# A change to a kernel

A Trainium2 kernel in raw Bass. Each change is traced through the code before it is run; then its result is given, and at the end why.

## The inputs

From the reference program:

~~~python
D_MODEL = 1024
BATCH = 1
SEQ = 512
DEPTH = 1
D_MIX = D_MODEL
GLA_HEADS = 4
GLA_DV = D_MIX // 2 // GLA_HEADS
GLA_DK = GLA_DV // 2
GLA_LOWRANK = 16
GLA_TAU = 16.0
GLA_CHUNK = 64
SWA_HEADS = 8
SWA_KV_HEADS = 2
SWA_HD = (D_MIX - GLA_HEADS * GLA_DV) // SWA_HEADS
SWA_WINDOW = 128
D_FF = 2816
CONV_K = 3
EPS = 1e-6
GLA_Q = GLA_HEADS * GLA_DK
GLA_K = GLA_HEADS * GLA_DK
GLA_V = GLA_HEADS * GLA_DV
GLA_R = GLA_HEADS * GLA_DV
SWA_Q = SWA_HEADS * SWA_HD
SWA_K = SWA_KV_HEADS * SWA_HD
SWA_V = SWA_KV_HEADS * SWA_HD
SPLITS = (GLA_Q, GLA_K, GLA_V, GLA_R, GLA_LOWRANK, SWA_Q, SWA_K, SWA_V)
P_IN = sum(SPLITS)
DEPTH_2 = 2
HEAD_DIM = 64
FOX_HEADS = 8
NSA_HEADS = 8
NSA_KV_GROUPS = 2
NSA_GROUP_SIZE = NSA_HEADS // NSA_KV_GROUPS
CMP_BLOCK = 32
CMP_STRIDE = 16
SLC_BLOCK = 64
N_SELECT = 16
WINDOW = 512
Q_BLOCK = 128
POOL_WINDOWS = (2, 4, 8, 16)
POOL_GROUP = D_MODEL // len(POOL_WINDOWS)
FFN_HIDDEN = -(-8 * D_MODEL // (3 * 256)) * 256
RMS_EPS = 1e-6
BIG = 1e30
def setup_inputs(seed=0):
    out = dict(first_inputs(seed))
    for name, value in second_inputs(seed + 1).items():
        if name != "x":
            out[name + "_2"] = value
    return out
def setup_inputs(seed=0):
    import zlib
    import numpy as np
    out = dict(_drawn_inputs(seed))
    spreads = {}
    factors = {'b_alpha': 2.935,
     'gla_norm': 5.276,
     'q_norm': 8.0,
     'k_norm': 8.0,
     'sinks': 33.816,
     'ffn_norm': 3.578,
     'conv_b': 3.412,
     'nsa_cmp_pe_2': 6.157,
     'pool_scale_2': 3.695}
    for name, (base, spread) in spreads.items():
        noise = np.random.default_rng([zlib.crc32(name.encode()), seed]).standard_normal(out[name].shape)
        drawn = base * np.exp(spread * noise) if base else spread * noise
        out[name] = __import__('jax').numpy.asarray(drawn.astype(out[name].dtype))
    for name, factor in factors.items():
        out[name] = (out[name] * factor).astype(out[name].dtype)
    return out
~~~

## The kernel

This version passes the check below. Parts that the changes do not touch are left out, as marked.

~~~python
import numpy as np
import concourse.bass as bass
from concourse import mybir
from contextlib import ExitStack
P = 128
S = 512
D = 1024
KD = D // P
FF = 2816
KF = FF // P
WU = 8
EPS = 1e-6
HD = 64
# ... lines 14 to 19 left out
SLOPE = [2.0 ** -(h + 1) for h in range(NHEADS)]
NPOOL, MAXW = 4, 16
GW = D // NPOOL
RAW, SPL = 4, 2
PHASES = [("in_a", 19), ("out_a", 8), ("up_a", 44), ("down_a", 22), ("in_b", 23), ("out_b", 8),
          ("up_b0", 44), ("down_b0", 22), ("pool", 2), ("up_b1", 44), ("down_b1", 22)]
FIRST, COUNT, ORDER = {}, {}, [p[0] for p in PHASES]
_n = 0
for _name, _c in PHASES:
    FIRST[_name], COUNT[_name] = _n, _c
# ... lines 30 to 39 left out
DOWN_END = {(KF * (m + 1) - 1) // WU: m for m in range(KD)}
DOWN_INNER = [m for m in range(KD) if KF * (m + 1) % WU]
DOWN_BASE = {"down_a": 0, "down_b0": len(DOWN_INNER), "down_b1": 2 * len(DOWN_INNER)}
FLOW = [("norm", 0), ("gemm", "in_a"), ("mix_a", 0), ("gemm", "out_a"), ("norm", 1), ("gemm", "up_a"),
        ("gemm", "down_a"), ("norm", 2), ("gemm", "in_b"), ("mix_b", 0), ("gemm", "out_b"), ("post", 3),
        ("norm", 4), ("gemm", "up_b0"), ("gemm", "down_b0"), ("post", 5), ("norm", 6), ("gemm", "pool"),
        ("post", 7), ("norm", 8), ("gemm", "up_b1"), ("gemm", "down_b1"), ("post", 9)]
# ... lines 47 to 56 stand in the diff
                  ("g10", 8), ("g11", 8), ("g12", 8), ("g13", 8), ("pool_scale", 8), ("b_alpha", 2),
                  ("gla_norm", 1), ("q_norm", 1), ("k_norm", 1), ("b_f", 1)]:
    VEC[_name] = _c
    _c += _w
NVEC = _c
def build(nc, xT, vecs, conv, sinks, w_alpha2, pe, cmp_w1, cmp_w2, weights, yT, flow=FLOW):
# ... lines 63 to 65 left out
    n_units = FIRST[names[-1]] + COUNT[names[-1]]
    has_b = "in_b" in names
    ctx = ExitStack()
    with ctx:
        def sb(name, shape, dt=f32, where=ctx):
            return where.enter_context(nc.sbuf_tensor(name, shape, dt))
        def sem(name):
            return ctx.enter_context(nc.semaphore(name))
        raw = [sb(f"raw{i}", [P, WU * P]) for i in range(RAW)]
        whi = [sb(f"whi{i}", [P, WU * P], f32r) for i in range(SPL)]
        wlo = [sb(f"wlo{i}", [P, WU * P], f32r) for i in range(SPL)]
        x = sb("x", [P, KD * S])
        hhi = sb("hhi", [P, KD * S], f32r)
        hlo = sb("hlo", [P, KD * S], f32r)
        rstd = sb("rstd", [P, S])
        sq = sb("sq", [P, 3, S])
        sumsq = sq[:, 2, :]
        ident = sb("ident", [P, P])
        ones = sb("ones", [P, P])
# ... lines 85 to 88 left out
        ffn = ExitStack()
        ahi = sb("ahi", [P, KF * S], f32r, ffn)
        alo = sb("alo", [P, KF * S], f32r, ffn)
# ... lines 92 to 96 left out
        tmp.close()
        mt = sb("mt", [P, KD * S], f32, ffn)
# ... lines 99 to 104 stand in the diff
        aT = sb("aT", [P, 4 * S], f32, early)
        zsq = sb("zsq", [P, 4 * S], f32, early)
# ... lines 107 to 176 left out
        ps = ctx.enter_context(nc.psum_tensor("ps", [P, 8, S], f32))
        raw_ready = [sem(f"raw_ready{i}") for i in range(RAW)]
        hi_done, lo_done, unit_done = sem("hi_done"), sem("lo_done"), sem("unit_done")
        down_done = sem("down_done")
        evac = {p: sem(f"evac_{p}") for p in names}
        sq_ready, sq_used = sem("sq_ready"), sem("sq_used")
        sq_base = {p: 8 * k for k, p in enumerate(STREAMED.values())}
        zeroed = sem("zeroed")
        hid = {k: sem("hidden_" + k) for k in ("tap2", "tap1", "tap0", "silu", "prod", "ahi", "alo")}
        pair_base = {"up_a": 0, "up_b0": KF, "up_b1": 2 * KF}
        ms_ready, rstd_ln, rstd_ready = sem("ms_ready"), sem("rstd_ln"), sem("rstd_ready")
# ... lines 188 to 193 stand in the diff
        A = {k: sem("a_" + k) for k in (
            "svT", "svT_c", "nsq", "nms", "nln", "nrstd", "nq", "bias", "zero", "logit", "logit_b", "lsig",
            "decay", "rest", "eb", "enb", "ed", "qe", "ke", "kd", "kdT_c", "masked", "gvT_c", "st", "oc",
            "misc", "s", "m", "p", "rec", "scaled", "t", "tc", "pv", "sig", "og", "ohi", "olo")}
        B = {}
        if has_b:
            B = {k: sem("b_" + k) for k in (
                "gt", "gx", "gate", "forget", "fz_act", "pe", "hid", "gelu", "kcv", "cm_hi",
# ... lines 202 to 221 stand in the diff
        def units(eng, first, last, peel, step):
            for u in range(first, min(peel, last)):
                step(u, 0)
            first = max(first, peel)
            loops = (last - first) // 4
            if loops >= 2:
                with eng.Fori(0, loops) as i:
                    for u in range(first, first + 4):
                        step(u, i)
                first += 4 * loops
            for u in range(first, last):
                step(u, 0)
        def tile(buf, t):
            return buf[:, bass.ds(t * S, S)]
        def col(name, t=0):
# ... lines 237 to 242 stand in the diff
                   "sq2", "gv2", "sq3", "gv3", "gr0", "gr1", "gr2", "gr3"]
        ROW_A = {"sk": ZSK, "sv": ZSV, "lr": ZLR}
        ROW_A |= {f"{k}{t}": z + t for k, z, c in (("gk", ZGK, 2), ("gq", ZGQ, 2), ("gv", ZGV, 4), ("gr", ZGR, 4))
                  for t in range(c)}
        SOURCE_A = {name: row + 4 for name, row in ROW_A.items()} | {f"sq{t}": t for t in range(4)}
        UNIT_A = {name: u for u, name in enumerate(UNITS_A)}
        ALONE = {"in_a": 6, "in_b": 8}
# ... lines 250 to 260 left out
            return tile(zsq, int(name[2])) if name[:2] == "sq" else tile(za, ROW_A[name])
# ... lines 262 to 292 left out
        SOURCE = {"gt": 0, "q": 1, "kc": 5, "vc": 6, "ks": 7, "vs": 8, "kw": 9, "vw": 10}
# ... lines 294 to 354 left out
        FILLS = []
# ... lines 356 to 375 left out
        def _(sp):
# ... lines 377 to 382 left out
            def head_pair(t, n):
                first, c = SOURCE["q"] + 2 * (t % 2), HD * (t // 2)
                sp.dma_start(raw[n % RAW][:, :].rearrange("p (j a c) -> p j a c", a=2, c=HD),
                             weights["in_b"][first:first + 2, :, :].rearrange("a p (j c) -> p j a c", c=P)
                             [:, :, :, c:c + HD]).then_inc(raw_ready[n % RAW], 16)
            def source(p, u):
                return SOURCE[UNITS_B[u]] if p == "in_b" else SOURCE_A[UNITS_A[u]] if p == "in_a" else u
            for p in names:
                n0 = FIRST[p]
                def load(u, i, p=p, n0=n0):
                    n = n0 + u
                    if n >= RAW:
                        sp.wait_ge(lo_done, n - RAW + 1 + 4 * i)
                    if p == "in_b" and UNITS_B[u][0] == "q":
                        head_pair(int(UNITS_B[u][1]), n)
                    else:
                        for first, end, t, c in pieces(p, source(p, u)):
                            sp.dma_start(raw[n % RAW][:, first * P:end * P],
                                         weights[p][bass.ds(t + 4 * i, 1), :, c * P:(c + end - first) * P]
                                         .rearrange("a p c -> (a p) c")).then_inc(raw_ready[n % RAW], 16)
                    for (name, h), after in SWAPS if p in ("in_b", "out_b") else []:
                        if after == n - mix_unit:
                            swap(name, h)
                    if n == 0:
                        for m in range(1, KD, 2):
# ... lines 408 to 414 stand in the diff
        def _(pool):
            pool.dma_start(convw[:, :], conv).then_inc(ld_vec, 16)
# ... lines 417 to 443 left out
            if "in_a" in names:
                for k in range(1, len(PAIRS_A) + 1):
                    w = P * min(PAIRS_A[k - 1][1] + 1, 2)
                    pool.wait_ge(A["rec"], k)
                    for s in (2 * k - 2, 2 * k - 1):
                        part = pA[:, s % 6, 2 * P - w:2 * P]
                        pool.tensor_scalar(part, part, fcA[:, s:s + 1], invc[:, 0:1], ALU.mult, ALU.mult
                                           ).then_inc(A["scaled"], 1)
            if has_b:
# ... lines 453 to 477 left out
                for k in range(STEPS_B):
                    for s in (2 * k - 2, 2 * k - 1) if 0 <= k - 1 < NPAIR else []:
# ... lines 480 to 485 left out
                        else:
                            c = HD * b + 32 + 3 * (2 * t + hh) + (1 if kind == "slc" else 2)
                            pool.tensor_scalar(ptile(s)[:, 0:w], ptile(s)[:, 0:w], fcB[:, s:s + 1], gates[:, c:c + 1],
                                               ALU.mult, ALU.mult).then_inc(B["scaled"], 1)
                    for t in range(4):
                        if k == nsa_at(t) + 1:
                            pool.wait_ge(B["cmp"], 5 * t + 1)
                            pool.tensor_tensor(pg, pg, over_keys(cst[:, 0:8]), ALU.subtract).then_inc(B["cmp_pool"], 1)
                        if k == nsa_at(t) + 3:
                            pool.wait_ge(B["cmp"], 5 * t + 5)
                            pool.tensor_tensor(pg, pg, over_keys(cst[:, 8:16]), ALU.mult).then_inc(B["cmp_pool"], 1)
                    for u in finished_at("in_b", k):
                        n = mix_unit + u + 2
                        pool.wait_ge(hi_done, n + 1)
# ... lines 500 to 505 stand in the diff
                    w = 2 << g
                    pair = band[:, 2 * g:2 * g + 2, :]
                    fill(pool.memset(pair, 1.0 / w))
                    fill(pool.tensor_copy(band[:, 2 * g + 1, 0:w - 1], invc[:, 0:w - 1]))
                    fill(select(pair, [[0, 2], [-1, P + MAXW]], w - 1, 1, ALU.is_ge, 0.0))
                fill(select(band[:, :, :], [[0, 2 * NPOOL], [1, P + MAXW]], 0, -1, ALU.is_ge, 0.0))
# ... lines 512 to 524 stand in the diff
                    return
                if p[:2] == "up":
                    if u % 2:
                        hidden(p, u, i)
                elif p[:4] == "down":
                    if u in DOWN_END:
                        m = DOWN_END[u]
                        if m in DOWN_INNER:
                            act.wait_ge(down_done, DOWN_BASE[p] + DOWN_INNER.index(m) + 1)
                        else:
                            act.wait_ge(unit_done, n + 1)
                        normalized(p, m, m % 4, None)
                elif p[:3] == "out":
                    act.wait_ge(unit_done, n + 1)
                    normalized(p, u, out_bank(p, u), None)
            def normalized(p, m, bank, scale):
                if p in XMODE:
                    act.wait_ge(evac[p], m + 1)
                if m >= 2:
                    act.wait_ge(sq_used, sq_base[p] + m - 1)
# ... lines 545 to 551 stand in the diff
            def hidden(p, u, i):
                k, f, fi = hid, u // 2, 2 * i
                done = pair_base[p] + f + fi
                if f >= 1 or p != "up_a":
                    act.wait_ge(k["prod"], done)
                if p == "up_a":
                    for s in range(2):
                        c = f + s * KF
                        act.wait_ge(evac[p], u + s + 4 * i)
                        act.activation(cvt[:, s, :], pre[:, s, :], ACT.Identity,
                                       bias=convw[:, bass.ds(3 * 2 * KF + c + fi, 1)],
                                       scale=convw[:, bass.ds(2 * 2 * KF + c + fi, 1)]).then_inc(k["tap2"], 1)
                    act.wait_ge(k["tap0"], 2 * f + 1 + 2 * fi)
                    act.activation(sil[:, :], cvt[:, 0, :], ACT.Silu).then_inc(k["silu"], 1)
                else:
                    act.wait_ge(evac[p], u + 4 * i)
                    act.activation(sil[:, :], pre[:, 0, :], ACT.Silu).then_inc(k["silu"], 1)
                act.wait_ge(k["prod"], done + 1)
                act.activation(tile(ahi, f + fi), gated[:, :], ACT.Copy).then_inc(k["ahi"], 1)
            def gemm(p):
                n0, count = FIRST[p], ALONE.get(p, COUNT[p])
                if p[:2] == "up":
                    act.preload_act_table(ACT.Silu)
                if p[:4] == "down":
                    act.preload_act_table_set(LN_EXP)
# ... lines 577 to 588 stand in the diff
                    split_hi(n, 0)
            def statistics(e):
# ... lines 591 to 598 stand in the diff
                    elif e in BOUNDARY:
                        act.wait_ge(x_done, 8 * POSTS.index(e - 1) + m + 1)
                    if m == 0 and e == 0:
                        act.wait_ge(ld_gain, 16)
                    act.activation(tile(hhi, m), tile(x, m), ACT.Copy, scale=col(GAIN[e], m)).then_inc(h_hi, 1)
                    if e in BOUNDARY:
# ... lines 605 to 612 stand in the diff
                    act.wait_ge(ms_ready, e + 1)
                    act.activation(rcol[:, :], ps[:, BANK_TOK, 0:NB], ACT.Ln, bias=epsc[:, 0:1]).then_inc(rstd_ln, 1)
                    act.wait_ge(rstd_ln, e + 1)
                    act.activation(rcol[:, :], rcol[:, :], ACT.Exp, scale=-0.5).then_inc(rstd_ready, 1)
                    return
                statistics(e)
            def mix_a():
                p = "in_a"
                def squared(i):
# ... lines 622 to 624 left out
                    act.wait_ge(evac[p], UNIT_A[name] + 1)
                    act.activation(sq[:, i % 2, :], arow(name), ACT.Square).then_inc(A["nsq"], 1)
                def rooted(i, bank):
# ... lines 628 to 630 left out
                    scale = 1.0 if i < 5 else float(D // P)
# ... lines 632 to 634 left out
                    act.activation(rst2[:, i % 2, :], rst2[:, i % 2, :], ACT.Exp, scale=-0.5).then_inc(A["nrstd"], 1)
# ... lines 636 to 663 left out
                for k in range(STEPS_A):
# ... lines 665 to 673 left out
                    for s in (2 * k, 2 * k + 1) if k < len(PAIRS_A) else []:
                        w = P * min(PAIRS_A[k][1] + 1, 2)
                        part = pA[:, s % 6, 2 * P - w:2 * P + 1]
# ... lines 677 to 711 left out
            def mix_b():
# ... lines 713 to 765 left out
                for k in range(STEPS_B):
# ... lines 767 to 796 left out
                    for kind, t, h in misc_at(k):
# ... lines 798 to 806 left out
                        if kind == "nc":
                            if t:
                                act.wait_ge(B["m"], 2 * (fox_at(t - 1) + 4))
                            act.activation(ncb[:, h, :], ps[:, 7, :], ACT.Copy, scale=-8.0).then_inc(B["misc_free"], 1)
                    for j, m in enumerate(OUT_ORDER):
                        if SPLIT_AT[j] == k:
                            act.wait_ge(unit_done, FIRST[p] + COUNT[p])
                            act.wait_ge(B["on"], out_added(m))
                            act.activation(tile(hhi, m), tile(outf, m), ACT.Copy).then_inc(B["ohi"], 1)
                    for u in finished_at(p, k):
                        beside(p, u)
            def pool_layer():
                p = "pool"
                act.wait_ge(rstd_ready, RSTD_OF[p] + 1)
                for g in range(NPOOL):
                    if g % 2:
                        act.wait_ge(unit_done, FIRST[p] + g // 2 + 1)
                    else:
                        act.wait_ge(B["z"], g // 2 + 1)
                    for b in range(ACT_Z[g]):
                        act.activation(zt[:, b, g * GW:g * GW + GW], ps[:, Z_BANK[g][b // 2], (b % 2) * GW:(b % 2) * GW + GW],
                                       ACT.Copy, scale=rcol[:, b:b + 1]).then_inc(B["zc_act"], 1)
# ... lines 829 to 836 stand in the diff
            act.preload_act_table_set(LN_EXP)
            act.wait_ge(const_0, 1)
            for kind, what in flow:
                if kind == "norm":
                    if what == 0:
                        split_hi(0, 0)
# ... lines 843 to 847 left out
                elif kind == "post":
                    statistics(what)
                elif kind == "mix_a":
                    mix_a()
                elif kind == "mix_b":
                    mix_b()
        @block.vector
# ... lines 855 to 861 stand in the diff
                if m >= 1:
                    dve.wait_ge(sq_used, sq_base[p] + m)
                dve.tensor_tensor(sumsq[:, :], sumsq[:, :], sq[:, m % 2, :], ALU.add).then_inc(sq_used, 1)
            def residual(p, m, bank):
                if p in XMODE:
                    dve.tensor_tensor(tile(x, m), ps[:, bank, :], tile(x, m), ALU.add).then_inc(evac[p], 1)
# ... lines 868 to 870 left out
            def evacuate(p, u, i):
                n = FIRST[p] + u
                if p[:2] == "in":
                    if u == 0:
                        dve.wait_ge(rstd_ready, RSTD_OF[p] + 1)
                    if p == "in_b":
                        row_free(u)
                    dve.wait_ge(unit_done, n + 1 + 4 * i)
                    bank = unit_bank(p, u)
                    out = arow(UNITS_A[u]) if p == "in_a" else zrow(UNITS_B[u])
                    dve.tensor_tensor(out, ps[:, bank, :], rstd[:, :], ALU.mult).then_inc(evac[p], 1)
                elif p[:2] == "up":
                    hidden(p, u, i)
                elif p[:4] == "down":
                    if u in DOWN_END:
                        m = DOWN_END[u]
                        if m in DOWN_INNER:
                            dve.wait_ge(down_done, DOWN_BASE[p] + DOWN_INNER.index(m) + 1)
                        else:
                            dve.wait_ge(unit_done, n + 1)
                        residual(p, m, m % 4)
                elif p[:3] == "out":
                    dve.wait_ge(unit_done, n + 1)
                    residual(p, u, out_bank(p, u))
# ... lines 895 to 910 left out
            def hidden(p, u, i):
# ... lines 912 to 938 left out
                else:
                    dve.wait_ge(evac[p], u + 1 + 4 * i)
                    other = pre[:, 1, :]
                dve.wait_ge(k["silu"], done + 1)
                if f >= 1 or p != "up_a":
                    dve.wait_ge(k["alo"], done)
                dve.tensor_tensor(gated[:, :], other, sil[:, :], ALU.mult).then_inc(k["prod"], 1)
                dve.wait_ge(k["ahi"], done + 1)
                dve.tensor_tensor(tile(alo, f + fi), gated[:, :], tile(ahi, f + fi).bitcast(f32),
                                  ALU.subtract).then_inc(k["alo"], 1)
            def gemm(p):
                n0, count = FIRST[p], ALONE.get(p, COUNT[p])
                if p in sq_base:
                    clear_sum(p)
# ... lines 953 to 964 stand in the diff
                dve.wait_ge(zeroed, sorted(STREAMED).index(e) + 1)
            def beside(p, u):
                evacuate(p, u, 0)
                n = FIRST[p] + u + 2
                if n < n_units:
                    split_lo(n, 0)
            def norm(e):
                if e == 0:
                    dve.wait_ge(ld_gain, 16)
                if e - 1 not in POSTS and e != 2:
                    for m in range(KD):
                        lower(e, 8 * APPLIED.index(e), m)
                if e == 0:
                    split_lo(1, 0)
            def lower(e, base, m):
                dve.wait_ge(h_hi, base + m + 1)
                dve.scalar_tensor_tensor(out=tile(hlo, m), in0=tile(x, m), scalar=col(GAIN[e], m),
                                         in1=tile(hhi, m).bitcast(f32), op0=ALU.mult, op1=ALU.subtract
# ... lines 983 to 1001 stand in the diff
                    name = NORMS[i]
                    out = tile(za, ZGV + name) if i >= 5 else arow(name)
# ... lines 1004 to 1007 left out
                    else:
                        dve.wait_ge(evac[p], UNIT_A[name] + 1)
                    dve.scalar_tensor_tensor(out=out, in0=out, scalar=col(gain), in1=rst2[:, i % 2, :],
                                             op0=ALU.mult, op1=ALU.mult).then_inc(A["nq"], 1)
# ... lines 1012 to 1021 left out
                dve.scalar_tensor_tensor(out=la[:, :], in0=la[:, :], scalar=0.0, in1=eb[:, :], op0=ALU.min,
                                         op1=ALU.subtract).then_inc(A["decay"], 1)
# ... lines 1024 to 1107 left out
            def mix_b():
# ... lines 1109 to 1127 left out
                for kv in range(2):
                    zt = zrow(("kc", "vc")[kv])
                    dve.wait_ge(evac[p], UNIT[("kc", "vc")[kv]] + 1)
                    for part in (1, 0):
                        out = zt if part == 0 else kvp[:, kv, :]
                        add = cpe[:, 32 * kv + 16 * part:32 * kv + 16 * part + 16]
# ... lines 1134 to 1175 left out
                for k in range(STEPS_B):
# ... lines 1177 to 1180 left out
                    if k < NPAIR:
                        for s in (2 * k, 2 * k + 1):
                            kind, t, hh, b = item(s)
                            w = P * (b + 1)
                            if kind == "fox":
                                dve.wait_ge(B["misc_free"], MISC_NO["nc", t, hh] + 1)
                                bias, scale = ncb[:, hh, 0:w], -0.125
                            else:
                                bias, scale = distB[:, S - w:S], -0.125 * SLOPE[2 * t + hh]
# ... lines 1190 to 1192 left out
                            dve.tensor_tensor_reduce(out=ptile(s)[:, 0:w], in0=ps[:, s % 2, 0:w], in1=bias,
                                                     scale=scale, scalar=3e38, op0=ALU.add, op1=ALU.min,
# ... lines 1195 to 1204 left out
                    for o, (last, kind, t, c) in enumerate(FILLS):
                        if last + 4 == k:
                            dve.wait_ge(B["half"], o + 1)
                            part, rest = ps[0:HD, 4 + o % 2, :], sq[0:HD, o % 2, :]
# ... lines 1209 to 1256 left out
            def pool_layer():
# ... lines 1258 to 1260 left out
                dve.tensor_tensor(gscale[:, :], vec[:, VEC["pool_scale"]:VEC["pool_scale"] + KD],
                                  vec[:, VEC[GAIN[7]]:VEC[GAIN[7]] + KD], ALU.mult).then_inc(B["gscale"], 1)
                dve.wait_ge(rstd_ready, RSTD_OF[p] + 1)
                for g in range(NPOOL):
                    if g % 2:
# ... lines 1266 to 1279 stand in the diff
                        split_lo(0, 0)
                    norm(what)
                elif what == "pool":
                    pool_layer()
                elif kind == "gemm":
                    gemm(what)
                elif kind == "post":
                    post(what)
                elif kind == "mix_a":
                    mix_a()
                elif kind == "mix_b":
# ... lines 1291 to 1298 stand in the diff
            def operand_ready(p, k):
                if p in RSTD_OF:
                    pe_.wait_ge(h_lo, 8 * list(RSTD_OF).index(p) + k + 1)
                else:
                    pe_.wait_ge(A["olo"] if p == "out_a" else B["olo"], k + 1)
            def block_mm(p, u, j, bank, first, last):
# ... lines 1305 to 1311 stand in the diff
                    if j == 0:
                        pe_.wait_ge(lo_done, FIRST[p] + u + 1)
                        if unit_bank(p, u) < 4:
                            pe_.wait_ge(evac[p], u - 3)
                        elif unit_bank(p, u - 1) == 6:
                            pe_.wait_ge(evac[p], u)
                    last = block_mm(p, u, j, unit_bank(p, u), j == 0, j == 7)
                    if j == 7:
                        last.then_inc(unit_done, 1)
            def gemm(p):
                n0 = FIRST[p]
# ... lines 1323 to 1329 stand in the diff
                            pe_.wait_ge(hid["alo"], pair_base[up] + KF - 1)
                        for j in range(WU):
                            m, r = (WU * u + j) // KF, (WU * u + j) % KF
                            if r == 0 and m >= 4:
# ... lines 1334 to 1340 stand in the diff
                        return
                    if u >= 4:
                        pe_.wait_ge(evac[p], u - 3 + 4 * i)
                    e = RSTD_OF.get(p)
                    order = {"out_a": [4, 5, 6, 7, 0, 1, 2, 3], "out_b": OUT_ORDER}.get(p, range(KD))
                    for k, j in enumerate(order):
                        if u < 2 and k < EARLY.get(p, 0):
# ... lines 1348 to 1350 left out
                        last = block_mm(p, u, j, out_bank(p, u), k == 0, k == KD - 1)
                        if u == 0 and e in BOUNDARY:
# ... lines 1353 to 1364 stand in the diff
                    pe_.matmul(ps[:, BANK_MS, :], ones[:, :], sumsq[:, :], start=True, stop=True).then_inc(ms_ready, 1)
                    return
                for m in range(KD):
                    squares(e, m)
            def squares(e, m):
                if e == 0 and m == 0:
                    pe_.wait_ge(const_0, 1)
                pe_.wait_ge(bsq_ready, 8 * BOUNDARY.index(e) + m + 1)
# ... lines 1373 to 1378 left out
                last.then_inc(ms_ready if m == KD - 1 else bsq_used, 1)
            def mix_a():
                p = "in_a"
                def mean(i, bank):
# ... lines 1383 to 1507 left out
            def mix_b():
# ... lines 1509 to 1579 left out
                def products(k):
                    kind, t, c = PAIRS[k]
                    o = fill_of(k)
                    bank, end = 4 + o % 2, FILLS[o][0]
                    first = k == (FILLS[o - 1][0] + 1 if o else 0)
# ... lines 1585 to 1658 left out
            def pool_layer():
                p, e = "pool", RSTD_OF["pool"]
                def linear(g, blocks=range(NB)):
                    n = FIRST[p] + g // 2
                    pe_.wait_ge(lo_done, n + 1)
                    for b in blocks:
                        out = ps[:, Z_BANK[g][b // 2], (b % 2) * GW:(b % 2) * GW + GW]
                        for k in range(2):
# ... lines 1667 to 1669 left out
                            hi, lo = [h[:, m * S + b * P:m * S + b * P + P] for h in (hhi, hlo)]
# ... lines 1671 to 1673 left out
                    if NB - 1 in blocks:
                        last.then_inc(unit_done if g % 2 else B["z"], 1)
# ... lines 1676 to 1682 left out
                pe_.wait_ge(B["zc_act"], ACT_Z[0])
                linear(3, [2, 3])
                pe_.wait_ge(B["band"], 1)
                for m in range(KD):
                    g = m // 2
# ... lines 1688 to 1694 stand in the diff
                                          band[:, 2 * g + (b == 0), 0:P], start=b == 0, stop=False)
                    for b in range(1, NB):
                        c = b * P
                        last = pe_.matmul(ps[:, MEAN_BANK[m], c:c + MAXW], zt[:, b - 1, m * P:m * P + P],
                                          band[:, 2 * g, P:P + MAXW], start=False, stop=b == NB - 1)
                    last.then_inc(B["mean"], 1)
# ... lines 1701 to 1724 left out
def arrays_of(i):
# ... lines 1726 to 1728 left out
    gq, gk, gv, gr, glr, sq, sk, sv = [w[:, c[k]:c[k + 1]] for k in range(8)]
# ... lines 1730 to 1740 left out
    in_b = np.concatenate([gt, _pairs(nq, 1), kc, vc, ks, vs, kw, vw, fv, fq, fk], 1)
# ... lines 1742 to 1747 left out
        "in_b": _tiles(in_b, 23), "out_b": _tiles(out_b, 8),
# ... lines 1749 to 1772 left out
def program(nc, arrays, flow=FLOW):
# ... lines 1774 to 1787 left out
~~~

## The check

Each version is built for the chip and then run in the instruction-level simulator with its race detector on. The run must end, and the outputs must be finite and agree with the reference within bounds. A version can fail by a data race, a semaphore race, a deadlock, NaN or inf, wrong values, a read of memory that it has not written, or a refusal by the build. The simulator fills memory that was never written with NaN and refuses most reads of bytes that still belong to an earlier tile.

## Change 1, to the kernel above

~~~diff
--- before.py
+++ after.py
@@ -47,10 +47,13 @@
 GAIN = {0: "mix_norm", 1: "ffn_norm", 2: "g00", 3: "g01", 4: "g02", 5: "g03", 6: "g10", 7: "g11",
         8: "g12", 9: "g13"}
 STREAMED = {1: "out_a", 2: "down_a", 3: "out_b", 5: "down_b0", 7: "pool", 9: "down_b1"}
-BOUNDARY = [0, 4, 6, 8]
+BOUNDARY = [0, 6]
+RAMP = [4, 8]
+AHEAD = 3
 APPLIED = [0, 1, 2, 4, 6, 8]
 POSTS = [3, 5, 7, 9]
 XMODE = ("out_a", "down_a")
+EXTRA = {FIRST[p] + u: u for p in ("up_b0", "up_b1") for u in range(AHEAD)}
 VEC = {}
 _c = 0
 for _name, _w in [("mix_norm", 8), ("ffn_norm", 8), ("g00", 8), ("g01", 8), ("g02", 8), ("g03", 8),
@@ -99,6 +102,7 @@
         band = sb("band", [P, 2 * NPOOL, P + MAXW], f32, ffn)
         gscale = sb("gscale", [P, KD], f32, ffn)
         rcol = sb("rcol", [P, NB], f32, ffn)
+        hx = sb("hx", [P, 2, S], f32, ffn)
         ffn.close()
         ma = ExitStack()
         early = ExitStack()
@@ -188,6 +192,8 @@
         bsq_ready, bsq_used = sem("bsq_ready"), sem("bsq_used")
         h_hi, h_lo = sem("h_hi"), sem("h_lo")
         post_done, x_done = sem("post_done"), sem("x_done")
+        hx_ready, ramp_sq, ramp_sum = sem("hx_ready"), sem("ramp_sq"), sem("ramp_sum")
+        last_scaled, last_sum, last_added = sem("last_scaled"), sem("last_sum"), sem("last_added")
         ld_x, ld_gain, ld_vec, ld_cmp = [sem(f"ld_x{m}") for m in range(KD)], sem("ld_gain"), sem("ld_vec"), sem("ld_cmp")
         filled, const_0, const_a, const_b = sem("filled"), sem("const_0"), sem("const_a"), sem("const_b")
         stored = sem("stored")
@@ -202,20 +208,24 @@
                 "cm_lo", "vt", "v_hi", "v_lo", "conv_hi", "conv_lo", "const_r",
                 "misc", "misc_free", "cmp", "cmp_pool", "cexp", "ct_hi", "ct_lo", "nc",
                 "s", "m", "p", "fac", "scaled", "t", "hi", "lo", "pv", "half", "on", "ohi", "olo",
-                "band", "gscale", "z", "zc_act", "zc_dve", "mean")}
+                "band", "gscale", "mcopy", "z", "zc_act", "zc_dve", "mean")}
             SWAP = {k: sem("swap_" + k) for k in ("ks", "kw", "fk0", "fk1")}
         BANK_MS = 4
+        BANK_RSTD, BANKS_T = 7, (5, 6)
+        LAST = 9
+        ON_POOL = [0, 2, 4]
+        ON_DVE = [m for m in range(KD) if m not in ON_POOL]
         LN_EXP = "natural_log_exp_and_others"
         RSTD_OF = {"in_a": 0, "up_a": 1, "in_b": 2, "up_b0": 4, "pool": 6, "up_b1": 8}
         BANK_TOK = 7
         Z_BANK = [(0, 1), (2, 3), (5, 6), (4, 0)]
         MEAN_BANK = [1, 7, 2, 3, 5, 6, 7, 1]
-        COPIED = 2
+        DVE_COPIES = 4
         ACT_Z = [2, 2, 2, 0]
         def z_before(counts, g):
             return sum(counts[0:g + 1])
         if flow[-1][0] == "post":
-            final_sem, final_count = x_done, 8 * (POSTS.index(flow[-1][1]) + 1)
+            final_sem, final_count = None, 0
         else:
             final_sem, final_count = evac[names[-1]], 8
         mix_unit = FIRST["in_b"]
@@ -237,6 +247,10 @@
             return vec[:, VEC[name] + t:VEC[name] + t + 1]
         def peel_of(p):
             return COUNT[p] if p[:4] == "down" else 4
+        def whigh(n):
+            return ahi[:, (16 + 2 * EXTRA[n]) * S:(18 + 2 * EXTRA[n]) * S] if n in EXTRA else whi[n % SPL][:, :]
+        def wlow(n):
+            return alo[:, (16 + 2 * EXTRA[n]) * S:(18 + 2 * EXTRA[n]) * S] if n in EXTRA else wlo[n % SPL][:, :]
         PAIRS_A = [(t, b) for t in range(4) for b in range(NB)]
         ZSK, ZSV, ZLR, ZGK, ZGQ, ZGV, ZGR = 0, 1, 2, 3, 5, 7, 11
         UNITS_A = ["sk", "sq0", "sv", "lr", "gk0", "gk1", "gq0", "gq1", "sq1", "gv0", "gv1",
@@ -408,7 +422,12 @@
                             sp.dma_start(x[:, m * S:m * S + S], xT[:, m * S:m * S + S]).then_inc(ld_x[m], 16)
                 units(sp, 0, COUNT[p], COUNT[p] if p[:2] == "in" else peel_of(p), load)
             for m in range(KD):
-                sp.wait_ge(final_sem, final_count - KD + m + 1)
+                if final_sem is not None:
+                    sp.wait_ge(final_sem, final_count - KD + m + 1)
+                elif m in ON_POOL:
+                    sp.wait_ge(last_added, ON_POOL.index(m) + 1)
+                else:
+                    sp.wait_ge(last_sum, ON_DVE.index(m) + 1)
                 sp.dma_start(yT[:, m * S:m * S + S], x[:, m * S:m * S + S]).then_inc(stored, 16)
             sp.wait_ge(stored, 16 * KD)
         @block.gpsimd
@@ -500,6 +519,15 @@
                         pool.wait_ge(lo_done, n)
                         pool.tensor_tensor(wlo[n % SPL][:, :], raw[n % RAW][:, :], whi[n % SPL][:, :].bitcast(f32),
                                            ALU.subtract).then_inc(lo_done, 1)
+            def lower(e):
+                base = 8 * APPLIED.index(e)
+                for m in range(KD):
+                    pool.wait_ge(h_hi, base + m + 1)
+                    pool.wait_ge(hx_ready, 8 * RAMP.index(e) + m + 1)
+                    pool.tensor_tensor(tile(hlo, m), hx[:, m % 2, :], tile(hhi, m).bitcast(f32), ALU.subtract
+                                       ).then_inc(h_lo, 1)
+            if "up_b0" in names:
+                lower(4)
             if "pool" in names:
                 pool.wait_ge(unit_done, FIRST["down_b0"] + 1)
                 for g in range(NPOOL):
@@ -512,13 +540,23 @@
                 pool.tensor_tensor(band[:, :, 0:P], band[:, :, 0:P],
                                    ident[:, :].rearrange("p (a t) -> p a t", a=1).broadcast_to([P, 2 * NPOOL, P]),
                                    ALU.subtract).then_inc(B["band"], 1)
+            if "up_b1" in names:
+                lower(8)
+            if flow[-1] == ("post", LAST):
+                for m in ON_POOL:
+                    pool.wait_ge(last_scaled, m + 1)
+                    pool.tensor_tensor(tile(x, m), tile(x, m), tile(mt, m), ALU.add).then_inc(last_added, 1)
         @block.scalar
         def _(act):
             def split_hi(n, i):
                 act.wait_ge(raw_ready[n % RAW], raw_loaded(n) + 16 * i)
-                if n >= SPL:
+                if n in EXTRA:
+                    act.wait_ge(unit_done, n - EXTRA[n] - 7 if n < FIRST["pool"] else FIRST["pool"])
+                elif n - AHEAD in EXTRA:
+                    act.wait_ge(unit_done, n - AHEAD)
+                elif n >= SPL:
                     act.wait_ge(unit_done, n - SPL + 1 + 4 * i)
-                act.activation(whi[n % SPL][:, :], raw[n % RAW][:, :], ACT.Copy).then_inc(hi_done, 1)
+                act.activation(whigh(n), raw[n % RAW][:, :], ACT.Copy).then_inc(hi_done, 1)
             def evacuate(p, u, i):
                 n = FIRST[p] + u
                 if p[:2] == "in":
@@ -545,7 +583,7 @@
                 src = tile(x, m) if p in XMODE else ps[:, bank, :]
                 scale = 1.0 if scale is None else scale
                 act.activation(sq[:, m % 2, :], src, ACT.Square, scale=scale).then_inc(sq_ready, 1)
-                if p not in XMODE and not (p == "pool" and m >= COPIED):
+                if p not in XMODE and not (p == "pool" and m < DVE_COPIES):
                     act.activation(tile(mt, m), ps[:, bank, :], ACT.Copy).then_inc(evac[p], 1)
                 if p == "down_a":
                     act.activation(tile(hhi, m), tile(x, m), ACT.Copy, scale=col(GAIN[2], m)).then_inc(h_hi, 1)
@@ -577,12 +615,21 @@
                 def step(u, i):
                     split_hi(n0 + u, i)
                     evacuate(p, u - 2, i)
-                units(act, 2, count, peel_of(p), step)
+                first = 2
+                if n0 in EXTRA:
+                    for u in range(3):
+                        evacuate(p, u, 0)
+                    first = 5
+                units(act, first, count, max(peel_of(p), first), step)
                 for k in range(2):
+                    if k == 0 and n0 + count in EXTRA:
+                        split_hi(n0 + count, 0)
                     evacuate(p, count - 2 + k, 0)
-                    n = n0 + count + k
-                    if n < n_units:
-                        split_hi(n, 0)
+                    if n0 + count in EXTRA:
+                        for n in range(n0 + count + 1, n0 + count + AHEAD) if k == 0 else [n0 + count + AHEAD]:
+                            split_hi(n, 0)
+                    elif n0 + count + k < n_units:
+                        split_hi(n0 + count + k, 0)
             def beside(p, u):
                 n = FIRST[p] + u + 2
                 if n < n_units:
@@ -591,8 +638,26 @@
                 act.wait_ge(ms_ready, e + 1)
                 act.activation(rstd[:, :], ps[:, BANK_MS, :], ACT.Ln, bias=epsc[:, 0:1]).then_inc(rstd_ln, 1)
                 act.wait_ge(rstd_ln, e + 1)
-                act.activation(rstd[:, :], rstd[:, :], ACT.Exp, scale=-0.5).then_inc(rstd_ready, 1)
+                act.activation(ps[:, BANK_RSTD, :] if e in (3, 7, 9) else rstd[:, :], rstd[:, :], ACT.Exp, scale=-0.5
+                               ).then_inc(rstd_ready, 1)
+            def ramp(e):
+                base, k = 8 * APPLIED.index(e), RAMP.index(e)
+                for m in range(KD):
+                    act.wait_ge(x_done, 8 * POSTS.index(e - 1) + m + 1)
+                    act.activation(tile(hhi, m), tile(x, m), ACT.Copy, scale=col(GAIN[e], m)).then_inc(h_hi, 1)
+                    if m >= 2:
+                        act.wait_ge(h_lo, base + m - 1)
+                    act.activation(hx[:, m % 2, :], tile(x, m), ACT.Copy, scale=col(GAIN[e], m)).then_inc(hx_ready, 1)
+                    if m >= 3:
+                        act.wait_ge(ramp_sum, 7 * k + m - 2)
+                    act.activation(sq[:, m % 2, :] if m else ps[:, BANK_MS, :], tile(x, m), ACT.Square
+                                   ).then_inc(ramp_sq, 1)
+                split_hi(FIRST[["up_b0", "up_b1"][k]] + AHEAD + 1, 0)
+                statistics(e)
             def norm(e):
+                if e in RAMP:
+                    ramp(e)
+                    return
                 for m in range(KD if e != 2 else 0):
                     if e == 0:
                         act.wait_ge(ld_x[m], 16)
@@ -605,8 +670,8 @@
                         if m >= 2:
                             act.wait_ge(bsq_used, 7 * BOUNDARY.index(e) + m - 1)
                         act.activation(sq[:, m % 2, :], tile(x, m), ACT.Square).then_inc(bsq_ready, 1)
-                    if e == 6 and m == 6:
-                        split_hi(FIRST["pool"] + 2, 0)
+                    if e == 6 and m in (3, 5):
+                        split_hi(FIRST["pool"] + 2 + (m == 5), 0)
                 if e == 0:
                     split_hi(1, 0)
                 if e == 6:
@@ -829,8 +894,8 @@
                 for m in range(KD):
                     act.wait_ge(B["mean"], m + 1)
                     normalized(p, m, MEAN_BANK[m], col("pool_scale", m))
-                    if m == 3:
-                        split_hi(FIRST[p] + 3, 0)
+                    if m in (0, 2):
+                        split_hi(FIRST[p] + 4 + (m == 2), 0)
             act.dma_start(vec[:, :], vecs).then_inc(ld_gain, 16)
             for m in range(0, KD, 2):
                 act.dma_start(x[:, m * S:m * S + S], xT[:, m * S:m * S + S]).then_inc(ld_x[m], 16)
@@ -855,7 +920,7 @@
         def _(dve):
             def split_lo(n, i):
                 dve.wait_ge(hi_done, n + 1 + 4 * i)
-                dve.tensor_tensor(wlo[n % SPL][:, :], raw[n % RAW][:, :], whi[n % SPL][:, :].bitcast(f32),
+                dve.tensor_tensor(wlow(n), raw[n % RAW][:, :], whigh(n).bitcast(f32),
                                   ALU.subtract).then_inc(lo_done, 1)
             def summed(p, m):
                 dve.wait_ge(sq_ready, sq_base[p] + m + 1)
@@ -953,12 +1018,22 @@
                 def step(u, i):
                     split_lo(n0 + u, i)
                     evacuate(p, u - 2, i)
-                units(dve, 2, count, count if p == "in_b" else peel_of(p), step)
+                first = 2
+                if n0 in EXTRA:
+                    split_lo(n0 + AHEAD + 1, 0)
+                    for u in range(3):
+                        evacuate(p, u, 0)
+                    first = 5
+                units(dve, first, count, count if p == "in_b" else max(peel_of(p), first), step)
                 for k in range(2):
+                    if k == 0 and n0 + count in EXTRA:
+                        split_lo(n0 + count, 0)
                     evacuate(p, count - 2 + k, 0)
-                    n = n0 + count + k
-                    if n < n_units:
-                        split_lo(n, 0)
+                    if n0 + count in EXTRA:
+                        for n in range(n0 + count + 1, n0 + count + AHEAD) if k == 0 else [n0 + count + AHEAD]:
+                            split_lo(n, 0)
+                    elif n0 + count + k < n_units:
+                        split_lo(n0 + count + k, 0)
             def clear_sum(p):
                 e = next(e for e, q in STREAMED.items() if q == p)
                 dve.memset(sumsq[:, :], 0.0).then_inc(zeroed, 1)
@@ -983,19 +1058,55 @@
                                          ).then_inc(h_lo, 1)
             def post(e):
                 dve.wait_ge(rstd_ready, e + 1)
+                if e == LAST:
+                    last_post()
+                    return
+                if e + 1 in RAMP:
+                    ramp(e)
+                    return
                 base = 8 * POSTS.index(e)
-                split = e + 1 in APPLIED
                 for m in range(KD + 1):
                     if m < KD:
-                        kept = e == 7 and m >= COPIED
-                        dve.scalar_tensor_tensor(out=tile(mt, m), in0=ps[:, MEAN_BANK[m], :] if kept else tile(mt, m),
-                                                 scalar=gscale[:, m:m + 1] if e == 7 else col(GAIN[e], m),
+                        dve.scalar_tensor_tensor(out=tile(mt, m), in0=tile(mt, m), scalar=col(GAIN[e], m),
                                                  in1=rstd[:, :], op0=ALU.mult, op1=ALU.mult).then_inc(post_done, 1)
-                    if m >= 1 and split:
+                    if m >= 1:
                         lower(e + 1, 8 * APPLIED.index(e + 1), m - 1)
                     if m < KD:
                         dve.wait_ge(post_done, base + m + 1)
                         dve.tensor_tensor(tile(x, m), tile(x, m), tile(mt, m), ALU.add).then_inc(x_done, 1)
+            def ramp(e):
+                base, k = 8 * POSTS.index(e), RAMP.index(e + 1)
+                def squares_added(m):
+                    dve.wait_ge(ramp_sq, 8 * k + m + 1)
+                    if m >= 2:
+                        dve.wait_ge(ramp_sum, 7 * k + m - 1)
+                    dve.tensor_tensor(sumsq[:, :] if m == KD - 1 else ps[:, BANK_MS, :], sq[:, m % 2, :],
+                                      ps[:, BANK_MS, :], ALU.add).then_inc(ramp_sum, 1)
+                for m in range(KD):
+                    out = ps[:, BANKS_T[m % 2], :]
+                    if m >= 2:
+                        dve.wait_ge(x_done, base + m - 1)
+                    dve.scalar_tensor_tensor(out=out, in0=tile(mt, m),
+                                             scalar=gscale[:, m:m + 1] if e == 7 else col(GAIN[e], m),
+                                             in1=ps[:, BANK_RSTD, :], op0=ALU.mult, op1=ALU.mult).then_inc(post_done, 1)
+                    dve.wait_ge(post_done, base + m + 1)
+                    dve.tensor_tensor(tile(x, m), tile(x, m), out, ALU.add).then_inc(x_done, 1)
+                    if m >= 3:
+                        squares_added(m - 2)
+                squares_added(KD - 2)
+                squares_added(KD - 1)
+            def last_post():
+                for m in range(KD):
+                    k = ON_DVE.index(m) if m in ON_DVE else None
+                    if k is not None and k >= 2:
+                        dve.wait_ge(last_sum, k - 1)
+                    out = tile(mt, m) if k is None else ps[:, BANKS_T[k % 2], :]
+                    dve.scalar_tensor_tensor(out=out, in0=tile(mt, m), scalar=col(GAIN[LAST], m),
+                                             in1=ps[:, BANK_RSTD, :], op0=ALU.mult, op1=ALU.mult
+                                             ).then_inc(last_scaled, 1)
+                    if k is not None:
+                        dve.wait_ge(last_scaled, m + 1)
+                        dve.tensor_tensor(tile(x, m), tile(x, m), out, ALU.add).then_inc(last_sum, 1)
             def mix_a():
                 p = "in_a"
                 def normed(i):
@@ -1266,14 +1377,21 @@
                         dve.wait_ge(unit_done, FIRST[p] + g // 2 + 1)
                     else:
                         dve.wait_ge(B["z"], g // 2 + 1)
+                    if g == 3:
+                        split_lo(FIRST[p] + 3, 0)
                     for b in range(ACT_Z[g], NB):
                         dve.tensor_scalar(zt[:, b, g * GW:g * GW + GW],
                                           ps[:, Z_BANK[g][b // 2], (b % 2) * GW:(b % 2) * GW + GW],
                                           rcol[:, b:b + 1], None, ALU.mult).then_inc(B["zc_dve"], 1)
                 for m in range(KD):
                     residual(p, m, MEAN_BANK[m])
-                split_lo(FIRST[p] + 3, 0)
+                    if m < DVE_COPIES:
+                        dve.tensor_copy(tile(mt, m), ps[:, MEAN_BANK[m], :]).then_inc(B["mcopy"], 1)
+                    if m == 2:
+                        split_lo(FIRST[p] + 4, 0)
+                split_lo(FIRST[p] + 5, 0)
                 dve.wait_ge(B["gscale"], 1)
+                dve.wait_ge(B["mcopy"], DVE_COPIES)
             for kind, what in flow:
                 if kind == "norm":
                     if what == 0:
@@ -1291,8 +1409,8 @@
                     mix_b()
         @block.tensor
         def _(pe_):
-            def three(out, slot, j, hi, lo, start, stop):
-                wh, wl = whi[slot][:, j * P:j * P + P], wlo[slot][:, j * P:j * P + P]
+            def three(out, n, j, hi, lo, start, stop):
+                wh, wl = whigh(n)[:, j * P:j * P + P], wlow(n)[:, j * P:j * P + P]
                 pe_.matmul(out, wh, hi, start=start, stop=False)
                 pe_.matmul(out, wh, lo, start=False, stop=False)
                 return pe_.matmul(out, wl, hi, start=False, stop=stop)
@@ -1305,7 +1423,7 @@
                 hi, lo = tile(hhi, j), tile(hlo, j)
                 if p == "out_a":
                     hi, lo = tile(oh, j), tile(ol, j)
-                return three(ps[:, bank, :], (FIRST[p] + u) % SPL, j, hi, lo, first, last)
+                return three(ps[:, bank, :], FIRST[p] + u, j, hi, lo, first, last)
             def beside(p, start, end):
                 for g in range(start, end):
                     u, j = ALONE[p] + g // 8, g % 8
@@ -1323,7 +1441,10 @@
                 up = {"down_a": "up_a", "down_b0": "up_b0", "down_b1": "up_b1"}.get(p)
                 def step(u, i):
                     n = n0 + u
-                    slot = n % SPL
+                    if n in EXTRA:
+                        if u == 0:
+                            ramp(p)
+                        return
                     pe_.wait_ge(lo_done, n + 1 + 4 * i)
                     if up:
                         if u == 0:
@@ -1334,7 +1455,7 @@
                                 pe_.wait_ge(evac[p], m - 3)
                             if m == 0 and r == KF - 1:
                                 pe_.wait_ge(hid["alo"], pair_base[up] + KF)
-                            last = three(ps[:, m % 4, :], slot, j, tile(ahi, r), tile(alo, r), r == 0, r == KF - 1)
+                            last = three(ps[:, m % 4, :], n, j, tile(ahi, r), tile(alo, r), r == 0, r == KF - 1)
                             if r == KF - 1 and j < WU - 1:
                                 last.then_inc(down_done, 1)
                         last.then_inc(unit_done, 1)
@@ -1353,12 +1474,34 @@
                             if k == KD - 1:
                                 last.then_inc(unit_done, 1)
                             squares(e, k)
+                        if u == AHEAD and k == 2 and e in RAMP:
+                            pe_.wait_ge(ramp_sum, 7 * (RAMP.index(e) + 1))
+                            pe_.matmul(ps[:, BANK_MS, :], ones[:, :], sumsq[:, :], start=True, stop=True).then_inc(ms_ready, 1)
                     if u == 0 and e in BOUNDARY:
                         return
                     last.then_inc(unit_done, 1)
                     if u == 0 and e is not None:
                         statistics(e)
                 units(pe_, 0, ALONE.get(p, COUNT[p]), peel_of(p), step)
+            def ramp(p):
+                n0, base = FIRST[p], 8 * APPLIED.index(RSTD_OF[p])
+                def low(k):
+                    pe_.wait_ge(h_lo, base + k + 1)
+                    for u in range(AHEAD):
+                        last = pe_.matmul(ps[:, u, :], whigh(n0 + u)[:, k * P:k * P + P], tile(hlo, k), start=False,
+                                          stop=k == KD - 1)
+                        if k == KD - 1:
+                            last.then_inc(unit_done, 1)
+                pe_.wait_ge(lo_done, n0 + AHEAD)
+                for k in range(KD):
+                    pe_.wait_ge(h_hi, base + k + 1)
+                    for u in range(AHEAD):
+                        for part, w in enumerate((whigh(n0 + u), wlow(n0 + u))):
+                            pe_.matmul(ps[:, u, :], w[:, k * P:k * P + P], tile(hhi, k), start=k == 0 and part == 0,
+                                       stop=False)
+                    if k:
+                        low(k - 1)
+                low(KD - 1)
             def statistics(e):
                 if e in STREAMED:
                     pe_.wait_ge(sq_used, sq_base[STREAMED[e]] + KD)
@@ -1688,7 +1831,7 @@
                     pe_.wait_ge(B["zc_act"], z_before(ACT_Z, g))
                     pe_.wait_ge(B["zc_dve"], z_before([NB - n for n in ACT_Z], g))
                     if m >= 6:
-                        pe_.wait_ge(evac[p], 2 if MEAN_BANK[m] == MEAN_BANK[1] else 1)
+                        pe_.wait_ge(B["mcopy"], 2 if MEAN_BANK[m] == MEAN_BANK[1] else 1)
                     for b in range(NB):
                         c = b * P
                         last = pe_.matmul(ps[:, MEAN_BANK[m], c:c + P], zt[:, b, m * P:m * P + P],
~~~

### Trace

1. Hunks in order.
- Constants: `BOUNDARY` loses 4 and 8; new `RAMP`, `AHEAD`, `EXTRA` (first three units of `up_b0`, `up_b1`).
- New SBUF `hx`; six new semaphores; `B["mcopy"]`; `BANK_RSTD` 7, `BANKS_T` (5, 6), `ON_POOL`, `DVE_COPIES`.
- `whigh`/`wlow`: `EXTRA` weights sit in `ahi`/`alo` tiles 16 to 21.
- SP: final stores wait on `last_added`/`last_sum`.
- Pool: `lower(4)`, `lower(8)` write `hlo`; last adds into `x`.
- ACT: `split_hi` waits; pool copies for m ≥ 4; `gemm` order; `statistics` to bank 7; `ramp`; pool splits moved.
- DVE: `split_lo`, `gemm` order, `post`, `ramp`, `last_post`, pool copies for m < 4.
- PE: `three` takes n; `ramp`; a `ms_ready` matmul at u = 3; wait on `mcopy`.

2. Unit numbers. FIRST: `out_b` 116, `up_b0` 124, `down_b0` 168, `pool` 190, `up_b1` 192, `down_b1` 236. `EXTRA` = {124, 125, 126, 192, 193, 194}.

3. Is every unit split once, in order?
- `up_b0`, ACT: the `out_b` tail gives 124, 125, 126, 127; `ramp` gives 128; the loop starts at u = 5, unit 129. DVE gives the same sequence, 128 at the top of `gemm`.
- Around the pool: the `down_b0` tail gives 190, 191; `norm(6)` gives 192, 193; `pool_layer` gives 194, 195; `ramp(8)` gives 196. DVE shows 193, 194, 195, 196; the line for 192 is left out.
- `hi_done` and `lo_done` therefore keep the value n + 1.

4. Weight slots. `split_hi(127)` writes `whi[1]`, last read by unit 123, and waits `unit_done >= 124`. `split_hi(128)` writes `whi[0]`, last read by 122, and waits 125. `split_hi(129)` waits 128, unit 127 finished. For 195 the wait is 192, covering unit 191. All three slots are guarded. Does 128's wait of 125 hang? PE `ramp` raises it after `low(7)`, which needs `h_lo` from Pool, which needs only ACT instructions earlier in `ramp`. No cycle.

5. Are `ahi`/`alo` tiles 16 to 21 free?
- For 192: the wait is `unit_done >= 190`, so `down_b0`, their last reader, has finished.
- For 124 to 126: the wait is 117, the first unit of `out_b`. Mixer buffers may alias these bytes after `ffn.close()`; the layout lines are left out.
- `hidden` rewrites tile 16 at pair f = 16, after `evac >= 33`, far beyond `unit_done` 127.

6. Loop form. `units(act, 5, 44, 5)`: loops = 39 // 4 = 9, u = 5..8, remainder 41..43. Evacuation covers u − 2 = 3..6 plus 4i. ACT `hidden` at u = 3 has f = 1, at u = 5 f = 2, plus 2i. PE has peel 4: u = 0 runs `ramp`, 1 and 2 return, 3 is unrolled, the loop covers 4..43. `u == AHEAD` fires once, outside the loop. SP peels 0..3 likewise.

7. `ms_ready` count. The u = 3 matmul raises it to e + 1 = 5; `statistics(4)` waits 5. The old `if u == 0 ... statistics(e)` is not reached, since `EXTRA` returns early. PE unit 127 needs `lo_done >= 128`, issued in the `out_b` tail before any wait on `rstd_ready`. DVE's `split_lo(128)` waits on ACT's split, which precedes `statistics`. The chain resolves.

8. Bank 4 in `ramp`. ACT writes the square at m = 0 into bank 4 after `x_done`, which follows `rstd_ready`, hence after the Ln read and the earlier PE write. ACT m = 1, 2 write `sq[:,1]`, `sq[:,0]`. DVE `squares_added(1)` waits `ramp_sq >= 8k+2`, adds into bank 4 with one PSUM input. `squares_added(2)` waits `ramp_sum >= 7k+1`. ACT m = 3 rewrites `sq[:,1]` after `ramp_sum >= 7k+1`, m = 7 after 7k+5 (the add of m = 5). m = 7 writes `sumsq`, raising 7(k+1), which PE awaits before overwriting bank 4 with `start=True`. Were `sq` slots free from the streamed phase? PE `statistics` waited `sq_used`, and that precedes `ms_ready`. Closed.

9. The scale step in DVE `ramp`: `in0=tile(mt, m)` in SBUF, `in1` bank 7, output bank 5 or 6. One PSUM input, fp32 write: legal by the Trainium skill, "PSUM — Partial Sum Buffer". Bank reuse at m = 2 waits `x_done >= base+1`. The add waits `post_done >= base+m+1`. For e = 3 base 0, e = 5 base 8, e = 7 base 16; e = 9 uses its own semaphores. Counts agree.

10. PE `ramp` writes banks 0 to 2 while DVE uses 4 to 7: disjoint. Earlier readers of banks 0 to 2 finished before `h_hi`? ACT's copies of `out_b` precede on ACT, and the last copy `normalized(7)` issues after its Square. The DVE reads `mt[7]` written by that copy; `rstd_ready` comes from a later ACT instruction, as for e = 5 and 9, where the arrangement predates the change; `residual`'s other branch is left out.

11. `hlo` and `hx`. Pool's write waits `h_hi` and `hx_ready`; `h_hi` follows `x_done`, after all `out_b` matmuls. `hx` slot reuse at m = 2 waits `h_lo >= base+1`, base 24. PE's general `operand_ready` uses `list(RSTD_OF).index`, equal to `APPLIED.index`. `h_lo` increments by DVE (`lower(6)`) and Pool are separated by whole phases. Pool operands are SBUF only.

12. Pool layer, new DVE copy: does it collide with ACT's Square on the same bank? For m < 4, ACT reads `ps[:, MEAN_BANK[m]]` in `normalized`, and DVE copies after `residual(p, m, ...)`. For non-`XMODE` phases `residual` must reach `summed`, which waits `sq_ready >= sq_base+m+1`; the call is left out, but `sq_used` has no other incrementer shown. That wait orders the copy after the Square, so after PE's `mean`. PE reuses bank 7 at m = 6 after `mcopy >= 2` and bank 1 at m = 7 after `mcopy >= 1`; each follows the Square. 

13. Bank 7 overwritten by `statistics(7)`: it held mean m = 6, read by ACT's Square and Copy earlier on ACT; the Ln with `ms_ready` and `rstd_ln` waits lies between. Mean m = 1 copy in bank 7 ended before PE's m = 6. Banks 5, 6 (means 4, 5) are written by DVE only after `rstd_ready`. `mt` tiles 0..3 are read after `mcopy >= 4`. For e = 3, mixer use of bank 7 ended with `out_b`.

14. `rstd` in SBUF now holds only the Ln for e = 3, 7, 9; their readers take bank 7. `post(5)` keeps `rstd`. `statistics(4)` rewrites `rstd` after `ms_ready` 5, later than all ramp reads.

15. `last_post`. `last_scaled` rises once per m; Pool waits m + 1 for m = 0, 2, 4. `ON_DVE` = [1, 3, 5, 6, 7], banks 5, 6, 5, 6, 5; k = 2 waits `last_sum >= 1`. SP waits match per m. Banks 5, 6 are unused by `down_b1` (m % 4).

16. Space: `hx` adds 4 KiB per partition within the `ffn` stack; the total cannot be formed.

17. Forecast. No printed line gives a certain fault. The riskiest new access is the DVE copy from `MEAN_BANK[m]`, closed by `dve.wait_ge(sq_ready, ...)` in `summed` and by PE's `mcopy` wait. Residual risk lies in aliasing of `ahi` tiles 16 to 21 during `out_b` and same-engine ordering on bank 7. A pass is the likeliest result, a data race the next.

Verdict before the run: it passes the check (chance of passing: 62 in 100).

### Result

The version failed with a data race.

~~~text
RaceCondition: Single-core race (core 0)
WRITE(whi1) without proper synchronization with prior op READ(whi1) which is PE instruction #4338, but this WRITE is only synchronized with PE instructions through #4336.
Prior Instruction I-9961 :  PE Matmult out=[dt.float32@ps_set+1536:[[4096, 128], [1, 512]]] in=[dt.float32r@hlo_set+1536:[[4096, 128], [1, 512]], dt.float32r@whi1_set+384:[[1024, 128], [1, 128]]] start_tensor_calc=False stop_tensor_calc=False tile_size=(128, 128) tile_position=(0, 0) 
Current Instruction I-2623 : ACT Activation wait:S[unit_done]>=126 out=[dt.float32r@whi1_set:[[1024, 128], [1, 1024]]] in=[dt.float32@raw1_set:[[1024, 128], [1, 1024]], 0, 1, 0] func=ActivationFunctionType.Copy  update:S[hi_done]++1
~~~

## Trying a fix

ACT's write of `whi1` from `raw1` waits only for `unit_done>=126`. That is `split_hi(129)`: 129 % 2 and 129 % 4 are both 1, and 129 - `AHEAD` = 126 is in `EXTRA`, so the new `elif` sets the wait to 126. PE's #4338 reads `whi1` at column 384, j = 3, into bank 3: unit 127, the slot's previous user. Finishing it raises `unit_done` to 128; 126 covers only 124 and 125. The `ms_ready` matmul after k = 2 likely gives #4336. The branch also drops `4 * i`, though 129 is split inside the loop. Unit 197 has the same slip in `up_b1`. Only units two places after an `EXTRA` unit, 127, 128, 195 and 196, need the exception. Testing `n - SPL` gives 129 and 197 the ordinary wait; changing the selection mends both splits.

~~~diff
--- before.py
+++ after.py
@@ -553,5 +553,5 @@
                 if n in EXTRA:
                     act.wait_ge(unit_done, n - EXTRA[n] - 7 if n < FIRST["pool"] else FIRST["pool"])
-                elif n - AHEAD in EXTRA:
+                elif n - SPL in EXTRA:
                     act.wait_ge(unit_done, n - AHEAD)
                 elif n >= SPL:
~~~

Units 129 and 197 now wait for 128 and 196, plus 4 per loop turn, so units 127 and 195 have finished with both `whi1` and `wlo1`. Units 127, 128, 195 and 196 keep their waits. PE needs only splits and ramp work already issued to finish 127, so no cycle appears, and no count or space changes. The remaining risk is a hidden second fault, chiefly the left-out layout under `ahi` tiles 16 to 21 or the pool phase. Chance of passing: 80 in 100.

The patched version passed the check.

The pass confirms that the slot wait was the fault; the patched version was not run on a chip. The patch cures it and keeps the ramp and extra slots, giving up only an unsafe early split. The cause says that 127, 128, 195 and 196 "need the exception": 127 and 195 do, being split before the ramp, but 128 and 196 could take the ordinary waits, 127 and 195. The run did not test the exception alone.

## Why change 1 failed

A weight slot may be rewritten only after its last reader's `unit_done`. The code kept this before the change with `n - SPL + 1 + 4 * i`. The Trainium skill, "Trainium Architecture — The Big Picture", says engines synchronize only through semaphores, so a chip could multiply the earlier unit's remaining blocks by the later unit's weights (not run).

The trace in hindsight. Step 4 visited the right lines and misread them: "`split_hi(129)` waits 128, unit 127 finished." It assumed the `n >= SPL` branch without testing `n - AHEAD in EXTRA`, although step 2 had listed 126 in `EXTRA`. "All three slots are guarded" is false for 129. For `up_b1`, only 195 was checked; 197 waits 194 where 196 is needed.

Steps 3 and 6 found that the loop starts at u = 5, unit 129, but did not notice that this branch has no `4 * i`. Step 17's "No printed line gives a certain fault" is false, and its riskiest access, the DVE copy from `MEAN_BANK[m]`, stands unchanged in the patched version.

To carry over. When a new special-case branch is put ahead of a general slot-reuse wait, list every unit that its condition catches, in each phase where it can hold, and compare each wait with that slot's last reader. Check also whether a caught unit lies inside a hardware loop whose wait needs the loop-index term.
